# A change to a kernel

A Trainium2 kernel in raw Bass. Each change is traced through the code before it is run; then its result is given, and at the end why.

## The inputs

From the reference program:

~~~python
D_MODEL = 1024
BATCH = 1
SEQ = 512
DEPTH = 2
CTX_LEN = 256
GRID_W = 64
FOURIER_WIDTH = D_MODEL // 4
N_FOURIER_HEADS = 4
FOURIER_HEAD_DIM = FOURIER_WIDTH // N_FOURIER_HEADS
V_HEAD_DIM = 64
QK_NOPE_DIM = 64
QK_ROPE_DIM = 32
QK_HEAD_DIM = QK_NOPE_DIM + QK_ROPE_DIM
N_MLA_HEADS = (D_MODEL - FOURIER_WIDTH) // V_HEAD_DIM
MLA_WIDTH = N_MLA_HEADS * V_HEAD_DIM
Q_LORA_RANK = 384
KV_LORA_RANK = 128
MIX_WIDTH = FOURIER_WIDTH + MLA_WIDTH
IN_PROJ_WIDTH = FOURIER_WIDTH + Q_LORA_RANK + KV_LORA_RANK + QK_ROPE_DIM
D_FF = 2816
CONV_WIDTH = 3
ROPE_THETA = 10000.0
NORM_EPS = 1e-6
Q_BLOCK = 128
SOFTMAX_SCALE = QK_HEAD_DIM ** -0.5
N_MOD = 6
A_HEADS = 4
A_DK = 128
A_DV = 128
CONV_K = 4
B_HEADS = 4
B_DK = 128
B_DV = 128
CHUNK = 64
C_HEADS = 16
C_KV_HEADS = 4
C_GROUP = C_HEADS // C_KV_HEADS
C_HD = 64
WINDOW = 128
D_FF_2 = 4 * D_MODEL
PLE_DIM = 256
EPS = 1e-6
N_EVEN = (DEPTH + 1) // 2
N_ODD = DEPTH // 2
A_QK = A_HEADS * A_DK
A_V = A_HEADS * A_DV
def setup_inputs(seed=0):
    out = dict(first_inputs(seed))
    for name, value in second_inputs(seed + 1).items():
        if name != "x":
            out[name + "_2"] = value
    return out
def setup_inputs(seed=0):
    import zlib
    import numpy as np
    out = dict(_drawn_inputs(seed))
    spreads = {}
    factors = {'g_mix': 8.0,
     'b_fourier': 6.483,
     'g_q_a': 8.0,
     'g_kv_a': 8.0,
     'g_ffn': 4.046,
     'b_dw': 4.325,
     'i_bias_b_2': 200.0,
     'sinks_c_2': 2.7}
    for name, (base, spread) in spreads.items():
        noise = np.random.default_rng([zlib.crc32(name.encode()), seed]).standard_normal(out[name].shape)
        drawn = base * np.exp(spread * noise) if base else spread * noise
        out[name] = __import__('jax').numpy.asarray(drawn.astype(out[name].dtype))
    for name, factor in factors.items():
        out[name] = (out[name] * factor).astype(out[name].dtype)
    return out
~~~

## The kernel

This version passes the check below. Parts that the changes do not touch are left out, as marked.

~~~python
from contextlib import ExitStack, contextmanager
import numpy as np
import concourse.bass as bass
from concourse import mybir
from concourse.alu_op_type import AluOpType as ALU
ACT = mybir.ActivationFunctionType
F32 = mybir.dt.float32
I32 = mybir.dt.int32
AX = mybir.AxisListType.X
ds = bass.ds
P = 128
D = 1024
KT = D // P
NL, NC = 512, 256
# ... lines 15 to 24 left out
CHUNK = 64
# ... lines 26 to 33 left out
WSLOTS = 3
# ... lines 35 to 40 left out
    at, n = {}, 0
# ... lines 42 to 52 left out
        at[name] = n
        n += cols
    return at, n
COL, NV = vector_columns()
def shape_constants():
    parts = {}
# ... lines 59 to 65 left out
    parts["cos1"] = np.tile(np.cos(ang), (8, 1))
    parts["sin1"] = np.tile(np.concatenate([-np.sin(ang), np.sin(ang)]), (4, 1))
# ... lines 68 to 107 left out
    at, n = {}, 0
    for name, a in parts.items():
        at[name] = (n, a.shape[1])
        n += a.shape[1]
    return at, np.concatenate([np.asarray(a, np.float32) for a in parts.values()], 1)
# ... lines 113 to 120 left out
    for l, first in enumerate(([("projA", 16), ("projB", 16), ("outAB", 8)], [("qkv", 12), ("outC", 8)])):
# ... lines 122 to 134 left out
def tiles(a):
# ... lines 136 to 144 left out
    def up(self):
        assert self.base <= self.lane.raised < self.base + self.n
        self.lane.raised += 1
        return self.lane.sem, self.step
    def at(self, k):
        assert 0 < k <= self.n
        return self.lane.sem, self.step * (self.base + k)
class Tiles:
    def __init__(self, hi, lo):
        self.hi, self.lo = hi, lo
    def high(self, k):
        return self.hi.at(k + 1)
    def __call__(self, k):
        return self.lo.at(k + 1)
LANES = {"pe": 24, "act": 32, "dve": 42, "pool": 8, "dma": 10, "ada": 8}
class Core:
# ... lines 161 to 169 left out
        self.WHI = sb("WHI", WSLOTS * UN, dt=F32R)
        self.WLO = sb("WLO", WSLOTS * UN, dt=F32R)
        self.VEC = sb("VEC", NV)
        self.MOD = sb("MOD", DEPTH * NMOD * KT * 2)
        self.ONES = sb("ONES", P)
        self.ID = sb("ID", P)
        self.RS = sb("RS", W)
# ... lines 177 to 179 left out
        self.RC = sb("RC", 16)
# ... lines 181 to 185 left out
        self.PS = stack.enter_context(nc.psum_tensor("PS", [P, 8 * 512], F32))
# ... lines 187 to 190 left out
        self.units_done = sem("units_done")
        self.pos = self.fetched = self.hi_made = self.lo_made = 0
        self.bank_free = {}
# ... lines 194 to 197 left out
    def mark(self, engine, n=1):
        lanes = self.lanes[engine]
        self.turn[engine] += 1
        return Mark(lanes[self.turn[engine] % len(lanes)], n, 16 if engine in ("dma", "ada") else 1)
# ... lines 202 to 211 left out
    def room(self, n, dt=F32):
# ... lines 213 to 226 left out
        self.high = None
# ... lines 228 to 231 left out
    def bank(self, b, n=512, lo=0, p0=0, p1=P):
        return self.PS[p0:p1, 512 * b + lo:512 * b + lo + n]
    def x(self, k, lo=0, n=NL):
        return self.X[:, k * self.stride + lo:k * self.stride + lo + n]
    def h(self, k, lo=0, n=NL):
        return self.H[:, k * self.stride + lo:k * self.stride + lo + n]
    def ht(self, j, lo=0, n=NL):
# ... lines 239 to 244 left out
    def vec(self, name, j=0, n=1):
        a = COL[name] + j
        return self.VEC[:, a:a + n]
    def a(self, lo, n, p0=0, p1=P):
# ... lines 249 to 268 left out
def split_hi(c, act, upto):
    while c.hi_made < min(upto, len(c.order)):
# ... lines 271 to 273 left out
        if p >= WSLOTS:
            act.wait_ge(c.units_done, p - WSLOTS + 1)
        act.activation(c.WHI[:, w:w + UN], c.RING[:, r:r + UN], ACT.Copy).then_inc(c.w_hi, 1)
        c.hi_made += 1
def split_lo(c, dve, upto):
    while c.lo_made < min(upto, len(c.order)):
# ... lines 280 to 282 left out
        dve.tensor_tensor(c.WLO[:, w:w + UN], c.RING[:, r:r + UN], c.WHI[:, w:w + UN].bitcast(F32), ALU.subtract).then_inc(c.w_lo, 1)
# ... lines 284 to 286 left out
MIXED = 5
def accumulator(c, p, n, slots=3):
    if n <= NL:
        return [(c.bank(banks_of(p, n, slots)[0], n), 0, n)]
    first, second = banks_of(p, n, slots)
    return [(c.bank(first), 0, NL), (c.bank(second, n - NL), NL, n - NL)]
def banks_of(p, n, slots):
    if slots == MIXED:
        return [4 + p % 2] if n <= NL else [2 * (p % 2), 2 * (p % 2) + 1]
# ... lines 296 to 302 stand in the diff
    cols = lambda j: width(j) if width else n
    ks = order or list(range(kt))
    block = c.stage()
    @block.tensor
    def _(pe):
        def begin(j):
            p = pos + j
            for b in banks_of(p, cols(j), slots):
                for token in c.bank_free.get(b, ()):
                    pe.wait_ge(*token)
                c.bank_free[b] = [free(j)]
            pe.wait_ge(c.w_lo, p + 1)
        def products(j, k, which=range(3)):
# ... lines 316 to 322 stand in the diff
            if k == ks[-1] and z == 2:
                mm.then_inc(c.units_done, 1)
# ... lines 325 to 339 stand in the diff
                weave(pe, k)
            if after <= k < after + third:
                if k == after:
                    begin(group)
                products(group, k - after)
            if tick is not None and k % 2:
                tick(pe, 2)
        for j in range(group, count):
            if fill is not None:
                fill(pe, j)
            first = third if j == group else 0
# ... lines 351 to 356 stand in the diff
    def turns(eng, take, split, then):
        if before is not None:
            before(eng)
        split(c, eng, pos + WSLOTS)
        for j in range(count):
            if tick is not None and j != 1:
                tick(eng, KT)
            if soon is not None and eng is c.nc.vector:
                soon(eng, j)
            eng.wait_ge(c.units_done, pos + j + 1)
            if take is not None:
                take(eng, j, accumulator(c, pos + j, cols(j), slots))
# ... lines 369 to 373 left out
    def _(act):
        turns(act, scalar, split_hi, scalar2)
    @block.vector
    def _(dve):
        turns(dve, vector, split_lo, vector2)
    @block.sync
    def _(sp):
        if early is not None:
            early(sp)
        for j in range(count):
            fetch(c, sp, args, min(pos + j + 2 + WSLOTS, last + SLOTS))
            if supply is not None:
                supply(sp, j)
    assert c.lo_made + SLOTS >= c.fetched
    c.pos += count
class AdaSet:
    def __init__(self, c, args, ring, rows, l, s, bank, slots):
        self.c, self.ring, self.rows, self.l, self.s, self.bank = c, ring, rows, l, s, bank
        self.source = args["w_ada"]
        self.slots = slots
        self.landed = [c.mark("ada", 2) for _ in range(KT)]
        self.summed = c.mark("pe", KT)
        self.copied = c.mark("act")
        self.turned = c.mark("pe")
        self.done = c.mark("dve", 2)
    def fetch(self, sp, k, emptied=None):
        if emptied is not None:
            sp.wait_ge(*emptied)
        for g in range(2):
            sp.dma_start(self.ring[self.slots[k]][g],
                         self.source[(self.l * 6 + 2 * self.s + g) * KT + k]).then_inc(*self.landed[k].up())
    def step(self, pe, k):
        c = self.c
        if k == 0:
            for token in c.bank_free.get(self.bank, ()):
                pe.wait_ge(*token)
# ... lines 410 to 424 left out
    def add(self, dve):
        c = self.c
        dve.wait_ge(*self.turned.at(1))
        sums = c.bank(self.bank).rearrange("p (q j t) -> p j q t", q=4, j=4)
        bias = c.vec(f"b_ada{self.l}", 16 * self.s, 16).rearrange("p (j q a) -> p j q a", j=4, a=1)
# ... lines 430 to 436 left out
class Squares:
    def __init__(self, c, nk, n, size, gain=None, room=None):
        self.c, self.nk, self.n, self.size, self.gain, self.room = c, nk, n, size, gain, room
        self.total = c.RS[:, 0:n] if room is None else room[:, 0:n]
        self.at = NC if room is None else NC + 8
        self.squared = c.mark("act", nk)
        self.added = c.mark("dve", nk - 2)
        self.summed = c.mark("pe")
# ... lines 445 to 449 left out
    def square(self, act, k, source, ready, bias=None):
# ... lines 451 to 459 left out
    def add(self, dve, k):
# ... lines 461 to 463 left out
        total = self.total
        dve.tensor_tensor(total, total, self.place(k), ALU.add).then_inc(*self.added.up())
    def sums(self, pe, fill=None):
        if not self.made:
            self.totals(pe)
            if fill is not None:
                fill()
            self.last(pe)
        return self.summed.at(1)
    def totals(self, pe, fresh=True):
        c = self.c
        self.made = True
        for token in c.bank_free.get(7, ()):
            pe.wait_ge(*token)
        pe.wait_ge(*self.added.at(self.nk - 2))
        for t in range(self.n // P):
            pe.matmul(c.bank(7, 1, self.at + t), self.total[:, t * P:(t + 1) * P], c.ONES[:, 0:1], start=(fresh and t == 0), stop=False,
                      skip_group_check=True)
    def last(self, pe):
        c = self.c
        pe.wait_ge(*self.squared.at(self.nk))
        for t in range(self.n // P):
            mm = pe.matmul(c.bank(7, 1, self.at + t), self.place(self.nk - 1)[:, t * P:(t + 1) * P], c.ONES[:, 0:1], start=False,
                           stop=True, skip_group_check=True)
        mm.then_inc(*self.summed.up())
class TwoSquares:
    def __init__(self, first, second):
        self.first, self.second = first, second
        self.n, self.nk = first.n, first.nk
# ... lines 493 to 498 left out
class LateSquares:
    def __init__(self, c, nk, n, size):
        self.c, self.nk, self.n, self.size = c, nk, n, size
# ... lines 502 to 504 left out
    def square(self, act, k, source, ready, bias=None):
# ... lines 506 to 508 left out
        act.activation(self.c.sq(k, self.n), source, ACT.Square).then_inc(*self.squared.up())
    def sum_tile(self, pe, k):
        c = self.c
        if k == 0:
            for token in c.bank_free.get(7, ()):
                pe.wait_ge(*token)
# ... lines 515 to 520 left out
    def sums(self, pe):
        for k in range(self.given, self.nk):
            self.sum_tile(pe, k)
        return self.added.at(self.nk)
class MeanSquare:
    def __init__(self, c, squares):
        self.c, self.squares = c, squares
        self.taken = c.mark("dve", 2)
    def make(self):
        c = self.c
        summed = []
        block = c.stage()
        @block.tensor
        def _(pe):
            summed.append(self.squares.sums(pe))
            c.bank_free[7] = [self.taken.at(1)]
        @block.vector
        def _(dve):
            m = c.RC[:, 4:8]
            dve.wait_ge(*summed[0])
# ... lines 541 to 547 stand in the diff
    floored = c.mark("dve") if mean is not None else None
    n = squares.n
# ... lines 550 to 579 stand in the diff
            embedding.copy(act, 0)
        if mean is not None:
            act.wait_ge(*floored.at(1))
            act.activation(c.RC[:, 0:nt], c.RC[:, 0:nt], ACT.Sqrt).then_inc(*sqrt.up())
        else:
            act.wait_ge(*summed[0])
            act.activation(c.RC[:, 0:nt], c.bank(7, nt, NC), ACT.Sqrt, bias=c.EPSC[:, 0:1],
                           scale=1.0 / squares.size).then_inc(*sqrt.up())
        if ahead:
            split_hi(c, act, c.pos + WSLOTS)
    @block.vector
    def _(dve):
        if mean is not None:
            dve.wait_ge(*mean.taken.at(2))
            dve.wait_ge(*summed[0])
            dve.scalar_tensor_tensor(c.RC[:, 0:nt], c.bank(7, nt, NC), 1.0 / squares.size, c.RC[:, 4:4 + nt], ALU.mult,
                                     ALU.add).then_inc(*floored.up())
        dve.wait_ge(*sqrt.at(1))
        dve.reciprocal(c.RC[:, 8:8 + nt], c.RC[:, 0:nt]).then_inc(*rec.up())
        if ahead:
            split_lo(c, dve, c.pos + WSLOTS)
    return spread
def two_roots(c, squares, over):
    mean, sqrt, rec, spread = c.mark("dve", 3), c.mark("act"), c.mark("dve"), c.mark("pe", 2)
    summed = []
    block = c.stage()
    def idle_products(pe, count):
        b = banks_of(c.pos + 1, squares.n, 3)[0]
        for token in c.bank_free.get(b, ()):
            pe.wait_ge(*token)
        for _ in range(count):
            pe.matmul(c.bank(b, P), c.ONES[:], c.ID[:], start=True, stop=True)
    @block.tensor
    def _(pe):
# ... lines 614 to 621 left out
        for token in c.bank_free.get(6, ()):
            pe.wait_ge(*token)
        pe.wait_ge(*rec.at(1))
        for b in (6, 7):
# ... lines 626 to 628 left out
            mm.then_inc(*spread.up())
        c.bank_free[6] = c.bank_free[7] = [over]
    @block.scalar
    def _(act):
        act.wait_ge(*mean.at(3))
        act.activation(c.RC[:, 0:8], c.RC[:, 0:8], ACT.Sqrt).then_inc(*sqrt.up())
    @block.vector
    def _(dve):
        both, own = c.RC[:, 0:4], c.RC[:, 4:8]
        dve.wait_ge(*summed[0])
        dve.wait_ge(*summed[1])
        dve.tensor_scalar(own, c.bank(7, 4, NC), 1.0 / D, EPS, ALU.mult, ALU.add).then_inc(*mean.up())
        dve.wait_ge(*mean.at(1))
        dve.tensor_scalar(both, own, EPS, None, ALU.mult).then_inc(*mean.up())
        dve.wait_ge(*mean.at(2))
        dve.scalar_tensor_tensor(both, c.bank(7, 4, NC + 8), 1.0 / D, both, ALU.mult, ALU.add).then_inc(*mean.up())
        dve.wait_ge(*sqrt.at(1))
        dve.reciprocal(c.RC[:, 8:16], c.RC[:, 0:8]).then_inc(*rec.up())
# ... lines 647 to 664 stand in the diff
                o = xh[:, k * xw + a:k * xw + a + m]
                if shift is None:
                    ins = act.activation(o, place(k, a, m), ACT.Copy)
                else:
                    ins = act.activation(o, place(k, a, m), ACT.Identity, bias=shift(k, q))
            ins.then_inc(*hi.up())
    @block.vector
    def _(dve):
        def scale(k):
            if k >= 3:
                dve.wait_ge(*lo.at(k - 2))
            for q, a, m in parts:
                ins = dve.scalar_tensor_tensor(place(k, a, m), c.x(k, a, m), gain(k, q), root_of(c, a, m), ALU.mult, ALU.mult)
# ... lines 678 to 684 stand in the diff
                scale(k + 1)
            dve.wait_ge(*hi.at(k + 1))
            for q, a, m in parts:
                o = slice(k * xw + a, k * xw + a + m)
                if shift is None:
                    ins = dve.tensor_tensor(xl[:, o], place(k, a, m), xh[:, o].bitcast(F32), ALU.subtract)
# ... lines 691 to 696 stand in the diff
    nq = len(conds(squares.n))
    def prep(dve):
        if made is not None:
            dve.wait_ge(*made)
        for q in range(2):
            o = l * 2 * NMOD * KT + 2 * (part + 1) * KT + q
            dve.scalar_tensor_tensor(c.AV[:, q * KT:(q + 1) * KT], c.MOD[:, o:o + 2 * KT - 1:2], 1.0, c.vec(g, 0, KT),
                                     ALU.add, ALU.mult).then_inc(*gains.up())
        dve.wait_ge(*gains.at(2))
    return normalize(c, squares, lambda k, q: c.AV[:, q * KT + k:q * KT + k + 1], xp,
                     shift=lambda k, q: mod(c, l, part, k, q), prep=prep)
def pieces(c, source, xp, n, nk=KT):
    xh, xl, xw = xp
    hi, lo = c.mark("act", nk), c.mark("dve", nk)
    block = c.stage()
    @block.scalar
    def _(act):
        for k in range(nk):
            act.activation(xh[:, k * xw:k * xw + n], source(k, 0, n), ACT.Copy).then_inc(*hi.up())
    @block.vector
    def _(dve):
        for k in range(nk):
            dve.wait_ge(*hi.at(k + 1))
            q = slice(k * xw, k * xw + n)
            dve.tensor_tensor(xl[:, q], source(k, 0, n), xh[:, q].bitcast(F32), ALU.subtract).then_inc(*lo.up())
    return Tiles(hi, lo)
class Residual:
    def __init__(self, c, l, part, n, squares):
        self.c, self.l, self.part, self.n, self.squares = c, l, part, n, squares
        self.done = c.mark("dve", KT)
# ... lines 727 to 730 left out
        for q, (a, lo, m) in enumerate(acc):
# ... lines 732 to 737 left out
    def soon(self, dve, j):
        if self.squares is not None and j >= 2:
            self.squares.add(dve, j - 1)
def const(args, name, p=P):
    o, n = CAT[name]
    return args["consts"][0:p, o:o + n]
def ffn_up(c, args, l, n, xp, hidden, p0, m, ready, emptied, hooks):
    hh, hl, hw = hidden
    parts = conds(n)
# ... lines 747 to 749 left out
    gate, product, hi, lo_done = c.mark("act", m), c.mark("dve", m), c.mark("act", m), c.mark("dve", m)
# ... lines 751 to 756 left out
        for a, lo, w in acc:
# ... lines 758 to 775 left out
        for a, lo, w in acc:
# ... lines 777 to 780 left out
        for a, lo, w in acc:
# ... lines 782 to 789 left out
    def vector2(dve, j):
        i = j // 2
        if j % 2:
            dve.wait_ge(*hi.at(i + 1))
            q = slice(i * hw, i * hw + n)
            dve.tensor_tensor(hl[:, q], sg(i, 0, n), hh[:, q].bitcast(F32), ALU.subtract).then_inc(*lo_done.up())
        hooks.vector2(dve, j)
    linear(c, args, xp, KT, 2 * m, n, ready, lambda j: right.at(j + 1), scalar, vector, scalar2, vector2, fill=hooks.fill,
           supply=hooks.supply, early=hooks.early)
    return Tiles(hi, lo_done)
class Hooks:
    def __init__(self, sets, turn, count, first):
        self.sets, self.base, self.count, self.first = sets, turn, count, first
    def at(self, j, kinds):
        t = self.base + j - 3
        i, k = t // 10, t % 10
        return (self.sets[i], k) if 0 <= t and i < len(self.sets) and k in kinds else (None, 0)
# ... lines 807 to 817 left out
    def vector2(self, dve, j):
        ada, k = self.at(j, (9,)) if j >= 2 else (None, 0)
        if ada is not None:
            ada.add(dve)
    def supply(self, sp, j):
# ... lines 823 to 829 left out
    def early(self, sp):
# ... lines 831 to 835 left out
def ffn1(c, args, l, n, ready, xp, squares):
    with c.pair(n) as hidden, ExitStack() as stack:
# ... lines 838 to 842 left out
        else:
            room = stack.enter_context(c.room(3 * NL))
            squares = TwoSquares(squares, Squares(c, KT, n, D, gain=lambda k: c.vec("g_final", k), room=room))
        full = lambda k: (c.units_done, c.pos)
        first = c.pos + 2
# ... lines 848 to 878 left out
class TileNorm:
    def __init__(self, c, tiles_of, n, size, gain, factor, eps, at):
        self.c, self.tiles_of, self.n, self.size, self.gain = c, tiles_of, n, size, gain
        self.scale, self.eps, self.at = 1.0 / (size * factor * factor), eps, at
        nk = self.nk = len(tiles_of)
        self.squared, self.added = c.mark("act", nk), c.mark("pe", nk)
        self.sqrt, self.rec, self.spread, self.done = c.mark("act"), c.mark("dve"), c.mark("pe"), c.mark("dve", nk)
    def square(self, act, k, ready, emptied=None):
# ... lines 887 to 900 left out
    def root(self, act):
        nt = self.n // P
        act.wait_ge(*self.added.at(self.nk))
        act.activation(self.c.RC[:, 0:nt], self.c.bank(7, nt, NC), ACT.Sqrt, bias=self.eps, scale=self.scale).then_inc(*self.sqrt.up())
    def invert(self, dve):
        nt = self.n // P
# ... lines 907 to 910 left out
        for token in c.bank_free.get(6, ()):
# ... lines 912 to 917 left out
        c.bank_free[6] = c.bank_free[7] = [self.done.at(self.nk)]
# ... lines 919 to 925 left out
def in_proj(c, args, l, ready, xp, sets, qnorm, knorm):
    pr = A1["PROJ"]
    nq = W if l == 0 else NL
    done = c.mark("act", 7)
# ... lines 930 to 934 left out
        for a, lo, n in acc:
# ... lines 936 to 967 left out
    def vector2(dve, j):
        if j == 2:
            knorm.invert(dve)
        if j == 3:
            knorm.apply(dve)
        if j == 5:
            qnorm.invert(dve)
        if j == 6 and sets:
            sets[0].add(dve)
    def supply(sp, j):
# ... lines 978 to 982 left out
    linear(c, args, xp, KT, 7, W, ready, lambda j: done.at(j + 1), scalar, None, scalar2, vector2, width=width, fill=fill,
           supply=supply, slots=2 if l == 0 else MIXED, ahead=False)
    if sets:
        block = c.stage()
        @block.tensor
        def _(pe):
            sets[1].step(pe, 15 % KT)
            sets[1].turn(pe)
        @block.scalar
        def _(act):
            sets[1].copy(act)
        @block.vector
        def _(dve):
            sets[1].add(dve)
# ... lines 997 to 1001 left out
def mix_heads(c, args, l, proj_done, qnorm, knorm, xp, qh, kh, early, ada_done):
# ... lines 1003 to 1011 left out
    xh, xl, xw = xp
    steps = [(2 * p + z, i, 0 if i < 4 else NL, W if i < 4 else NC) for p in range(6) for i in range(tiles_q) for z in range(2)]
# ... lines 1014 to 1023 left out
    summed, v_out_a, v_out_d = c.mark("pe", 6), c.mark("act", 3), c.mark("dve", 3)
# ... lines 1025 to 1032 left out
    mixed, four = c.mark("pe", 2), c.mark("act", 2)
    scores, neg, probs, sums, normed = c.mark("pe", n_steps), c.mark("dve", n_steps), c.mark("act", n_steps), c.mark("dve", n_steps), c.mark("pool", n_steps)
    turned, pt_a, pt_v = c.mark("pe", n_steps), c.mark("act", n_steps), c.mark("dve", n_steps)
    o, o_out = c.mark("pe", n_steps // 2), c.mark("act", 6 * (1 + (l == 0)))
    hi, lo_out = c.mark("act", KT), c.mark("dve", KT)
    parts = 1 + (l == 0)
    NEG, SUM, REC = st, st + 72, st + 144
    first = (0, W, 2 * W)[c.pos % WSLOTS]
# ... lines 1041 to 1061 left out
    block = c.stage()
# ... lines 1063 to 1154 left out
        pe.matmul(c.bank(7, NL, p1=DROPE), c.a(A1["SWAP"], DROPE, 0, DROPE), c.a(pr + 6 * W, NL, 0, DROPE),
                  start=True, stop=True).then_inc(*swapped.up())
# ... lines 1157 to 1368 left out
        dve.tensor_tensor(t1, c.bank(7, NL, p1=DROPE), c.a(A1["SIN"], NL, 0, DROPE), ALU.mult).then_inc(*turned_k.up())
# ... lines 1370 to 1417 left out
    def _(pool):
        for kind, j in items:
            if kind == "score":
                n = steps[j][3]
                pool.wait_ge(*sums.at(j + 1))
                x = probs_at(j, 0, n)
                pool.tensor_scalar(x, x, c.a(REC + j % 8, 1), 1.0, ALU.mult, ALU.mult).then_inc(*normed.up())
# ... lines 1425 to 1448 left out
def chain_ab(c, args, xp, ready, made, stream, xo):
# ... lines 1450 to 1467 left out
    both = lambda j: c.a(SPARE + 2 * j * NL, 2 * NL, 0, NH2)
    small = lambda lo, n: c.a(o["SMALL"] + lo, n, 0, NH2)
    bias = lambda j: c.VEC[0:NH2, COL["rowb"] + j:COL["rowb"] + j + 1]
# ... lines 1471 to 1475 left out
    root = lambda j, n=16: c.a(o["ROOT"] + 16 * j, n)
# ... lines 1477 to 1500 left out
    mixed = lambda k: tile("OA", k) if k < 4 else tile("QB", k - 4)
# ... lines 1502 to 1574 left out
        last = lambda r: by_chunk(row4(r))[:, :, CHUNK - 1:CHUNK]
# ... lines 1576 to 1623 left out
        squared, summed = marks[0], marks[1]
# ... lines 1625 to 1681 left out
        def product(i):
            lv, h = LEVELS[i]
            b = 2 + i % 2
            own(pe, (b,), y_out.at(i + 1))
            pe.wait_ge(*bt.at(4 + i + 1))
            pe.wait_ge(*(t0.at(h + 1) if lv == 1 else t_new.at(i - 3)))
            for n in range(NCH):
                mm = pe.matmul(small_bank(b, n), cell("BT", i % 2, n), cell("T", h, n), start=True, stop=True)
            mm.then_inc(*y.up())
# ... lines 1691 to 1856 left out
        act.activation(root(0), c.bank(7, 16), ACT.Sqrt, scale=1.0, bias=c.EPSC[:, 0:1]).then_inc(*stat["K"][2].up())
# ... lines 1858 to 1892 left out
        act.activation(root(4), c.bank(7, 16), ACT.Sqrt, scale=1.0 / P, bias=c.EPSC[:, 0:1]).then_inc(*a_stat[2].up())
# ... lines 1894 to 1931 left out
        act.activation(root(2), c.bank(7, 16), ACT.Sqrt, scale=float(P), bias=c.EPSC[:, 2:3]).then_inc(*stat["Q"][2].up())
# ... lines 1933 to 1938 left out
    def apply(dve, marks, name, h, b, gain=None, times=None, done=None):
# ... lines 1940 to 2109 left out
    block = c.stage()
    @block.sync
    def _(sp):
        sp.wait_ge(c.units_done, c.pos)
        lv, causal = CAT["lv0"][0], CAT["causal"][0]
        for p in range(2):
            q = slice(p * CHUNK, p * CHUNK + CHUNK)
            sp.dma_start(c.a(o["MASK"], CHUNK, q.start, q.stop),
                         args["consts"][q, causal + q.start:causal + q.stop]).then_inc(*loaded.up())
            sp.dma_start(c.a(o["LV"], 6 * CHUNK, q.start, q.stop).rearrange("p (l c) -> p l c", c=CHUNK),
                         args["consts"][q, lv:lv + 6 * P].rearrange("p (l c) -> p l c", c=P)[:, :, q]).then_inc(*loaded.up())
# ... lines 2121 to 2140 left out
    def tick(eng, n=1):
        name = "pe" if eng is c.nc.tensor else "act" if eng is c.nc.scalar else "dve"
        for _ in range(n):
            advance(name, eng)
    def supply(sp, j):
# ... lines 2146 to 2149 left out
    linear(c, args, xp, KT, len(AB_UNITS), NL, ready, free, scalar, vector, scalar2, vector2, supply=supply, tick=tick, slots=2)
    @block.tensor
    def _(pe):
        while advance("pe", pe):
            pass
    @block.scalar
    def _(act):
        while advance("act", act):
            pass
    @block.vector
    def _(dve):
        while advance("dve", dve):
            pass
# ... lines 2163 to 2171 left out
        ready, made, stream = final_norms(c, squares, xp)
        done = chain_ab(c, args, xp, ready, made, stream, xo)
        squares = mix_out(c, args, xo, lambda k: done.at(OUT_ORDER.index(k) + 1), c.h, order=OUT_ORDER)
    c.high = None
    return squares
C_UNITS = (8, 9, 10, 11) + tuple(range(8))
# ... lines 2178 to 2185 left out
def place_c(j):
    o = A3
    return o["Q"] + j * NL if j < 8 else o["K"] + (j - 8) * (NL + P) + P if j < 10 else o["VT"] + (j - 10) * NL
class Steps:
# ... lines 2190 to 2194 left out
    def until(self, name, tick):
        while self.clock[name] < tick:
# ... lines 2197 to 2202 left out
        return more
    def finish(self, name, eng):
        while self.advance(name, eng):
            pass
    def tick(self, eng, n=1):
# ... lines 2208 to 2214 stand in the diff
    c1 = 6.28125
    c2 = float(np.float32(np.floor((two_pi - c1) * 2 ** 21) / 2 ** 21))
    c3 = float(two_pi - c1 - c2)
    magic = float(1.5 * 2 ** 23)
    NK = 8 * P
    MAX, NEG, SUM, SINK, REC = range(5)
    sink_of = [h for g in range(2) for j in range(4) for h in (8 * g + j, 8 * g + 4 + j)]
    place = lambda i: c.a(place_c(8 + i if i < 2 else i - 2), NL)
# ... lines 2223 to 2231 left out
    put = c.mark("act", 12)
    swapped, sined, cosined, roped = c.mark("pe", 10), c.mark("dve", 10), c.mark("pool", 10), c.mark("dve", 10)
    v_turned, v_put = c.mark("pe", 2), c.mark("dve", 2)
    scores, masked, top, neg = c.mark("pe", 8), c.mark("dve", 16), c.mark("dve", 16), c.mark("dve", 16)
    sink, probs, summed, rec = c.mark("act", 16), c.mark("act", 16), c.mark("dve", 16), c.mark("dve", 16)
    normed, turned, pt_a, pt_v = c.mark("pool", 16), c.mark("pe", 16), c.mark("act", 16), c.mark("dve", 16)
# ... lines 2238 to 2244 stand in the diff
                pe.wait_ge(*token)
            c.bank_free[b] = list(tokens)
    def swap(pe, i):
        own(pe, (2,), sined.at(i + 1))
        pe.wait_ge(*put.at(i + 1 if i < 2 else i + 3))
        if i == 0:
            pe.wait_ge(*loaded.at(3))
        pe.matmul(c.bank(2), partner, place(i), start=True, stop=True).then_inc(*swapped.up())
# ... lines 2253 to 2283 left out
    def pe_chain(pe):
# ... lines 2285 to 2287 left out
        for i in range(2):
            yield from steps.until("pe", 26 + 4 * i)
            own(pe, (3,), v_put.at(i + 1))
            pe.wait_ge(*put.at(3 + i))
# ... lines 2292 to 2312 left out
        act.activation(col(SINK, a), col(NEG, a), ACT.Exp, bias=c.vec("sink", sink_of[a])).then_inc(*sink.up())
# ... lines 2314 to 2371 left out
    def dve_chain(dve):
# ... lines 2373 to 2393 left out
        dve.tensor_scalar(sin, sin, c.vec("sign"), None, ALU.mult).then_inc(*tables.up())
# ... lines 2395 to 2403 left out
        for t in range(10):
# ... lines 2405 to 2410 left out
            if t >= 2:
                dve.wait_ge(*high.at(t - 1))
                q = slice((t - 2) * NL, (t - 1) * NL)
                dve.tensor_tensor(xl[:, q], c.bank(3), xh[:, q].bitcast(F32), ALU.subtract).then_inc(*low.up())
# ... lines 2415 to 2428 left out
    steps = Steps(c, pe=pe_chain, act=act_chain, dve=dve_chain)
    block = c.stage()
    @block.sync
    def _(sp):
        sp.wait_ge(c.w_lo, c.pos)
        for dst, src in ((partner, const(args, "swap32")), (c.a(o["MASK"], NK), const(args, "window")),
                         (tmp(0).bitcast(I32), args["positions"])):
            sp.dma_start(dst, src).then_inc(*loaded.up())
    @block.gpsimd
    def _(pool):
        for i in range(11):
            if i < 10:
                pool.wait_ge(*put.at(i + 1 if i < 2 else i + 3))
# ... lines 2442 to 2444 left out
                    pool.wait_ge(*roped.at(i - 1))
                pool.tensor_tensor(own_part(i), place(i), cos, ALU.mult).then_inc(*cosined.up())
            for a in (2 * i - 6, 2 * i - 5) if i >= 3 else ():
                pool.wait_ge(*rec.at(a + 1))
# ... lines 2449 to 2458 stand in the diff
        with c.room(2 * KT * NL, F32R) as heads:
# ... lines 2460 to 2467 stand in the diff
def block1(c, args):
    squares = Squares(c, KT, W, D)
    for l in range(DEPTH):
        n = W if l == 0 else NL
        early = c.mark("dma", 5)
        c.border = A1["HIGH"]
        with c.room(A1["HIGH"]) as c.low:
            with c.pair(W) as xp, ExitStack() as rooms:
                sets = []
                if l == 0:
                    ring, rows = rooms.enter_context(c.room(2 * ADA_STEPS * UN)), rooms.enter_context(c.room(512))
                    sets = begin(c, args, squares, ring, rows[:], early)
                else:
                    block = c.stage()
                    @block.sync
                    def _(sp):
                        sp.wait_ge(c.units_done, c.pos)
                        load_early(c, args, l, sp, early)
# ... lines 2486 to 2495 left out
        squares = Squares(c, KT, n, D)
# ... lines 2497 to 2506 left out
def begin(c, args, squares, room, rows, early):
# ... lines 2508 to 2513 left out
    block = c.stage()
    @block.sync
    def _(sp):
        sp.dma_start(c.VEC[:], args["vecs"]).then_inc(*loaded.up())
        sp.dma_start(c.ID[:], const(args, "ident")).then_inc(*loaded.up())
# ... lines 2519 to 2533 left out
    def _(dve):
        dve.memset(c.SC[:], 0.0).then_inc(*zero.up())
        dve.memset(c.ONES[:], 1.0).then_inc(*ones.up())
        dve.memset(c.EPSC[:, 0:1], EPS).then_inc(*ones.up())
        dve.memset(c.EPSC[:, 1:2], EPS / (SCALE1 * SCALE1)).then_inc(*ones.up())
        dve.memset(c.EPSC[:, 2:3], P * EPS).then_inc(*ones.up())
        for k in range(1, KT - 1):
            squares.add(dve, k)
        split_lo(c, dve, WSLOTS)
        sets[0].add(dve)
    @block.scalar
    def _(act):
        act.wait_ge(*loaded.at(2))
        act.wait_ge(*ones.at(4))
        act.wait_ge(*zero.at(1))
        act.activation(c.SC[:].rearrange("p (k a) -> p k a", a=32)[:, :, 0:2],
                       c.vec("c", 0, 2 * KT).rearrange("p (k a) -> p k a", a=2), ACT.Silu).then_inc(*silu.up())
        for k in range(KT):
            squares.square(act, k, c.x(k, 0, W), x_loaded[k // 4].at(1))
        split_hi(c, act, WSLOTS)
        sets[0].copy(act)
    @block.tensor
    def _(pe):
        pe.wait_ge(*silu.at(1))
        pe.wait_ge(*ones.at(4))
        for k in range(KT):
            sets[0].step(pe, k)
            if k == KT - 3:
                squares.sums(pe)
        sets[0].turn(pe)
    return sets
FINAL_ORDER = (5, 6, 7, 0, 1, 2, 3, 4)
def final_norms(c, squares, xp):
    gains, made = c.mark("dve"), c.mark("dve", KT)
    spread = []
    def prep(dve):
# ... lines 2570 to 2575 left out
    def _(dve):
        split_lo(c, dve, c.pos + WSLOTS)
# ... lines 2578 to 2584 left out
def mix_out(c, args, xp, ready, dst, bias=None, steps=None, order=None):
# ... lines 2586 to 2595 left out
    def soon(dve, j):
        if j >= 2:
            squares.add(dve, j - 1)
    weave, rest, slots = None, None, 3
    if steps is not None:
        slots = 2
        def weave(pe, k):
# ... lines 2603 to 2606 left out
        def rest(eng):
# ... lines 2608 to 2613 left out
    linear(c, args, xp, KT, KT, NL, ready, lambda j: done.at(j + 1), scalar, None, scalar2, before=rest, weave=weave,
           slots=slots, order=order, soon=soon)
    return squares
def add_normed(c, squares, gain, dst, xp, mean=None, up=None, embedding=None):
    scaled, added = c.mark("dve", KT), c.mark("dve", KT)
    hi, lo = c.mark("act", KT), c.mark("dve", KT)
    spread = root(c, squares, scaled.at(KT), mean, True, embedding)
    block = c.stage()
    xh, xl, xw = xp
    @block.vector
    def _(dve):
        def scale(k):
# ... lines 2626 to 2643 left out
    def _(act):
        for k in range(KT):
            act.wait_ge(*added.at(k + 1))
            act.activation(xh[:, k * xw:k * xw + NL], c.x(k), ACT.Copy,
                           scale=1.0 if up is None else c.vec(up, k)).then_inc(*hi.up())
            if embedding is not None and k != 2:
                embedding.copy(act, k + 1 if k < 2 else k)
    return Tiles(hi, lo)
class Embedding:
# ... lines 2653 to 2657 left out
    def product(self, pe, m):
# ... lines 2659 to 2672 left out
def ffn2(c, args, l, squares, mixed, last):
    with c.pair(NL) as xp, c.pair(NL) as hidden, c.room(4 * NL) as room, c.room(2 * D) as wp, c.room(2 * NL) as pl, \
# ... lines 2675 to 2680 left out
        mean = MeanSquare(c, inside)
# ... lines 2682 to 2684 left out
        def _(sp):
            sp.wait_ge(c.units_done, c.pos)
            sp.dma_start(wp[:], args["wple"][l]).then_inc(*loaded.up())
            sp.dma_start(pl[:], args["ple"][l]).then_inc(*loaded.up())
        full = lambda k: (c.units_done, c.pos)
        lo_x = ready
        for p, m in ffn_parts(32):
            relu, made, hi, lo = c.mark("act", m), c.mark("dve", m), c.mark("act", m), c.mark("dve", m)
# ... lines 2693 to 2695 left out
            def scalar(act, j, acc):
                if j >= 4:
                    act.wait_ge(*lo.at(j - 3))
                act.activation(re(j), acc[0][0], ACT.Relu).then_inc(*relu.up())
            def vector(dve, j, acc):
                dve.wait_ge(*relu.at(j + 1))
                dve.tensor_tensor(re(j), acc[0][0], re(j), ALU.mult).then_inc(*made.up())
            def scalar2(act, j):
                act.wait_ge(*made.at(j + 1))
                if j == 0:
                    act.wait_ge(c.units_done, emptied)
                act.activation(hh[:, j * hw:j * hw + NL], re(j), ACT.Copy).then_inc(*hi.up())
                if p == 0 and j < KT:
                    inside.square(act, j, c.x(j), lo_x(KT - 1))
            def vector2(dve, j):
                dve.wait_ge(*hi.at(j + 1))
                q = slice(j * hw, j * hw + NL)
                dve.tensor_tensor(hl[:, q], re(j), hh[:, q].bitcast(F32), ALU.subtract).then_inc(*lo.up())
                if p == 0 and 2 <= j < KT:
                    inside.add(dve, j - 1)
# ... lines 2716 to 2727 left out
            def add(dve, j):
                if squares is not None and j >= 2:
                    squares.add(dve, j - 1)
            linear(c, args, hidden, m, KT, NL, Tiles(hi, lo), lambda j: done.at(j + 1), None, take, square, soon=add)
            if p == 0:
# ... lines 2733 to 2743 stand in the diff
            embedding.product(pe, k + 3)
    def scalar(act, j, acc):
        if j >= 2:
            act.wait_ge(*done.at(j - 1))
        act.activation(sg(j), acc[0][0], ACT.Sigmoid).then_inc(*sig.up())
    def vector(dve, j, acc):
        dve.wait_ge(*sig.at(j + 1))
        dve.wait_ge(*embedding.copied.at(j + 1))
        dve.tensor_tensor(sg(j), sg(j), embedding.e(j), ALU.mult).then_inc(*prod.up())
        dve.wait_ge(*prod.at(j + 1))
        dve.tensor_tensor(c.x(j), c.x(j), sg(j), ALU.add).then_inc(*done.up())
# ... lines 2755 to 2760 stand in the diff
    def supply(sp, j):
        if last:
            sp.wait_ge(*done.at(j + 1))
# ... lines 2764 to 2775 stand in the diff
    for name, n in stages():
        first[name] = at
        at += n
    out = []
    for name, n in stages():
        if name == "projA":
            out += [-1 if kind == "gates" else first["proj" + kind] + t for kind, t in AB_UNITS]
        elif name != "projB":
            out += [first[name] + t for t in (IN_UNITS if name in ("in0", "in1") else C_UNITS if name == "qkv" else range(n))]
# ... lines 2785 to 2793 left out
def lay_out(x, c, ctx, c_ctx, w_ada, b_ada, g_mix, w_in, w_fourier, b_fourier, g_q_a, w_q_b, g_kv_a, w_kv_b, w_out,
# ... lines 2795 to 2800 left out
    def put(name, v):
# ... lines 2802 to 2827 left out
    put("inv_freq", np.tile(INV32, 4))
# ... lines 2829 to 2880 left out
~~~

## The check

Each version is built for the chip and then run in the instruction-level simulator with its race detector on. The run must end, and the outputs must be finite and agree with the reference within bounds. A version can fail by a data race, a semaphore race, a deadlock, NaN or inf, wrong values, a read of memory that it has not written, or a refusal by the build. The simulator fills memory that was never written with NaN and refuses most reads of bytes that still belong to an earlier tile. The race detector takes semaphore waits and drains, with what follows from them, as order. Queue order serves between TensorE's matmuls and transposes, except in the row-tile case below; on another engine it does not order a compute instruction's write after an earlier compute instruction's read, whatever the distance. It also counts as data races, when nothing orders them, two engines on one PSUM bank and 32-partition quadrant, reads included; two matmuls from different row tiles of one tiling mode into one bank and quadrant; and two Pool instructions in which different Q7 cores both read or both write the same 16 partitions, the cores being counted from each operand's start partition. A wait on an engine's compute instruction covers its earlier compute instructions. Most reads of SBUF or PSUM bytes last written under another tensor's name are refused, padding included.

## Change 1, to the kernel above

~~~diff
--- before.py
+++ after.py
@@ -296,7 +296,7 @@
     return [p % (2 if slots == 2 else 4)] if n <= NL else [2 * (p % slots), 2 * (p % slots) + 1]
 def linear(c, args, x, kt, count, n, ready, free, scalar=None, vector=None, scalar2=None, vector2=None, width=None,
            group=2, fill=None, before=None, supply=None, weave=None, slots=3, tick=None, third=0, order=None,
-           early=None, ahead=True, soon=None, after=1):
+           early=None, ahead=True, soon=None, after=1, raw=None):
     xh, xl, xw = x
     pos = c.pos
     last = pos + (count + WSLOTS if ahead else count)
@@ -316,7 +316,8 @@
             p = pos + j
             w = slice((p % WSLOTS) * UN + k * P, (p % WSLOTS) * UN + k * P + P)
             for z in which:
-                wt, xt = ((c.WHI, xh), (c.WLO, xh), (c.WHI, xl))[z]
+                h, l = raw[0:2] if raw is not None and j < group else (xh, xl)
+                wt, xt = ((c.WHI, h), (c.WLO, h), (c.WHI, l))[z]
                 for acc, lo, q in accumulator(c, p, cols(j), slots):
                     mm = pe.matmul(acc, wt[:, w], xt[:, k * xw + lo:k * xw + lo + q],
                                    start=(k == ks[0] and z == 0), stop=(k == ks[-1] and z == 2))
@@ -325,15 +326,16 @@
         for j in range(group):
             begin(j)
         for k in ks:
-            if isinstance(ready, Tiles):
-                pe.wait_ge(*ready.high(k))
+            first = raw[2] if raw is not None else ready
+            if isinstance(first, Tiles):
+                pe.wait_ge(*first.high(k))
                 for j in range(group):
                     products(j, k, range(2))
-                pe.wait_ge(*ready(k))
+                pe.wait_ge(*first(k))
                 for j in range(group):
                     products(j, k, range(2, 3))
             else:
-                pe.wait_ge(*ready(k))
+                pe.wait_ge(*first(k))
                 for j in range(group):
                     products(j, k)
             if weave is not None:
@@ -351,6 +353,8 @@
             if not first:
                 begin(j)
             for k in ks[first:]:
+                if raw is not None and j == group:
+                    pe.wait_ge(*ready(k))
                 products(j, k)
                 if tick is not None and k % 2:
                     tick(pe, 2)
@@ -541,7 +545,7 @@
             dve.tensor_scalar(m, c.bank(7, 4, NC), 1.0 / D, EPS, ALU.mult, ALU.add).then_inc(*self.taken.up())
             dve.wait_ge(*self.taken.at(1))
             dve.scalar_tensor_tensor(m, m, EPS, m, ALU.mult, ALU.mult).then_inc(*self.taken.up())
-def root(c, squares, over, mean=None, ahead=False, embedding=None, gap=4):
+def root(c, squares, over, mean=None, ahead=False, embedding=None, gap=4, parts=None):
     if isinstance(squares, TwoSquares):
         return two_roots(c, squares, over)
     sqrt, rec, spread = c.mark("act"), c.mark("dve"), c.mark("pe")
@@ -550,30 +554,45 @@
     nt = n // P
     summed = []
     block = c.stage()
-    @block.tensor
-    def _(pe):
-        b = banks_of(c.pos + 1, n, 3)[0]
-        for token in c.bank_free.get(b, ()):
-            pe.wait_ge(*token)
-        def idle_products(count):
-            for _ in range(count):
-                pe.matmul(c.bank(b, P), c.ONES[:], c.ID[:], start=True, stop=True)
-        summed.append(squares.sums(pe, lambda: embedding.product(pe, 0) if embedding is not None else idle_products(gap)))
-        idle_products(4)
+    def total(pe):
+        squares.totals(pe)
+        squares.last(pe)
+    def spread_out(pe):
         for token in c.bank_free.get(6, ()):
             pe.wait_ge(*token)
         pe.wait_ge(*rec.at(1))
         for t in range(nt):
-            out = c.bank(6, P, t * P) if t < 4 else c.bank(7, P, (t - 4) * P)
-            mm = pe.matmul(out, c.RC[:, 8 + t:9 + t].broadcast_to([P, P]), c.ID[:], start=True, stop=True)
+            mm = pe.matmul(c.bank(6, P, t * P), c.RC[:, 8 + t:9 + t].broadcast_to([P, P]), c.ID[:], start=True, stop=True)
         mm.then_inc(*spread.up())
-        if embedding is None:
-            idle_products(8)
-        else:
-            embedding.product(pe, 1)
-            embedding.product(pe, 2)
-        c.bank_free[6] = [over]
-        c.bank_free[7] = [over] if nt > 4 else [sqrt.at(1)]
+        c.bank_free[6], c.bank_free[7] = [over], [sqrt.at(1)]
+    if parts is None:
+        @block.tensor
+        def _(pe):
+            b = banks_of(c.pos + 1, n, 3)[0]
+            for token in c.bank_free.get(b, ()):
+                pe.wait_ge(*token)
+            def idle_products(count):
+                for _ in range(count):
+                    pe.matmul(c.bank(b, P), c.ONES[:], c.ID[:], start=True, stop=True)
+            summed.append(squares.sums(pe, lambda: embedding.product(pe, 0) if embedding is not None else idle_products(gap)))
+            idle_products(4)
+            for token in c.bank_free.get(6, ()):
+                pe.wait_ge(*token)
+            pe.wait_ge(*rec.at(1))
+            for t in range(nt):
+                out = c.bank(6, P, t * P) if t < 4 else c.bank(7, P, (t - 4) * P)
+                mm = pe.matmul(out, c.RC[:, 8 + t:9 + t].broadcast_to([P, P]), c.ID[:], start=True, stop=True)
+            mm.then_inc(*spread.up())
+            if embedding is None:
+                idle_products(8)
+            else:
+                embedding.product(pe, 1)
+                embedding.product(pe, 2)
+            c.bank_free[6] = [over]
+            c.bank_free[7] = [over] if nt > 4 else [sqrt.at(1)]
+    else:
+        summed.append(squares.summed.at(1))
+        parts += [total, spread_out]
     @block.scalar
     def _(act):
         if embedding is not None:
@@ -647,18 +666,21 @@
     return spread
 def root_of(c, lo, n):
     return c.bank(6, n) if lo == 0 else c.bank(7, n)
-def normalize(c, squares, gain, xp, shift=None, keep=None, prep=None, over=None, keep_spread=None, gap=4):
+def normalize(c, squares, gain, xp, shift=None, keep=None, prep=None, over=None, keep_spread=None, gap=4, pe_parts=None, between=None, rooted=None):
     n, nk = squares.n, squares.nk
     parts = conds(n)
     scaled, hi, lo = c.mark("dve", nk), c.mark("act", nk), c.mark("dve", nk)
     xh, xl, xw = xp
-    spread = root(c, squares, over or scaled.at(nk), gap=gap)
+    spread = root(c, squares, over or scaled.at(nk), ahead=pe_parts is not None, gap=gap, parts=pe_parts)
     if keep_spread is not None:
         keep_spread.append(spread)
     block = c.stage()
     place = keep or (lambda k, a, m: c.ht(k % 3, a, m))
     @block.scalar
     def _(act):
+        if rooted is not None:
+            act.wait_ge(*spread.at(1))
+            act.activation(c.RS[:, 0:n], c.bank(6), ACT.Copy).then_inc(*rooted.up())
         for k in range(nk):
             act.wait_ge(*scaled.at(k + 1))
             for q, a, m in parts:
@@ -678,7 +700,7 @@
             ins.then_inc(*scaled.up())
         if prep is not None:
             prep(dve)
-        dve.wait_ge(*spread.at(1))
+        dve.wait_ge(*(spread if rooted is None else rooted).at(1))
         scale(0)
         for k in range(nk):
             if k + 1 < nk:
@@ -691,6 +713,8 @@
                 else:
                     ins = dve.scalar_tensor_tensor(xl[:, o], place(k, a, m), shift(k, q), xh[:, o].bitcast(F32), ALU.add, ALU.subtract)
             ins.then_inc(*lo.up())
+            if between is not None:
+                between(dve, k)
     return Tiles(hi, lo)
 def modulated(c, l, g, part, squares, xp, made):
     gains = c.mark("dve", 2)
@@ -2208,7 +2232,7 @@
         name = [e for e in self.programs if self.engines[e] is eng][0]
         for _ in range(n):
             self.advance(name, eng)
-def chain_c(c, args, xp, ready, xh, xl):
+def chain_c(c, args, xp, ready, xh, xl, raw, evened, parts):
     o = A3
     scale = float(HD2 ** -0.5)
     two_pi = 2 * np.pi
@@ -2238,7 +2262,16 @@
     values, high, low = c.mark("pe", 8), c.mark("act", 8), c.mark("dve", 8)
     def scalar(act, j, acc):
         u = C_UNITS[j]
-        act.activation(c.a(place_c(u), NL), acc[0][0], ACT.Identity, bias=c.vec("b_qkv", u)).then_inc(*put.up())
+        source = acc[0][0]
+        if j < 2:
+            act.wait_ge(*evened.at(j + 1))
+            source = c.a(place_c(u), NL)
+        act.activation(c.a(place_c(u), NL), source, ACT.Identity, bias=c.vec("b_qkv", u)).then_inc(*put.up())
+    def roots(pe, k):
+        if k == 1:
+            parts[0](pe)
+        if k == 4:
+            parts[1](pe)
     def own(pe, banks, *tokens):
         for b in banks:
             for token in c.bank_free.get(b, ()):
@@ -2449,10 +2482,11 @@
                 for j in range(4):
                     ins = pool.tensor_scalar(s(a, j * 256, 256), s(a, j * 256, 256), col(REC, a, j, 1), 1.0, ALU.mult, ALU.mult)
                 ins.then_inc(*normed.up())
-    linear(c, args, xp, KT, 12, NL, ready, lambda j: put.at(j + 1), scalar, tick=steps.tick, slots=2)
+    linear(c, args, xp, KT, 12, NL, ready, lambda j: evened.at(j + 1) if j < 2 else put.at(j + 1), scalar, tick=steps.tick, slots=2,
+           raw=raw, weave=roots)
     return Tiles(high, low), steps
 FFN2_EMB = 2 * KT * NL * 2 + 4 * NL + 2 * D + 2 * NL
-def mixer_c(c, args, squares):
+def mixer_c(c, args, squares, tiles):
     with c.room(FFN2_EMB), c.room(KT * NL) as sums:
         y = lambda k: sums[:, k * NL:(k + 1) * NL]
     with c.pair(NL) as xp:
@@ -2460,8 +2494,15 @@
             xl, xh = heads[:, 0:KT * NL], heads[:, KT * NL:2 * KT * NL]
         with c.room(A3["END"]) as c.high:
             c.border = 0
-            ready = normalize(c, squares, lambda k, q: c.vec("gain10", k), xp, gap=9)
-            done, steps = chain_c(c, args, xp, ready, xh, xl)
+            evened, rooted, parts = c.mark("dve", 2), c.mark("act"), []
+            def even(dve, k):
+                if k == 4:
+                    for j in range(2):
+                        dve.wait_ge(c.units_done, c.pos + j + 1)
+                        dve.tensor_tensor(c.a(place_c(C_UNITS[j]), NL), accumulator(c, c.pos + j, NL, 2)[0][0], c.RS[:, 0:NL],
+                                          ALU.mult).then_inc(*evened.up())
+            ready = normalize(c, squares, lambda k, q: c.vec("gain10", k), xp, pe_parts=parts, between=even, rooted=rooted)
+            done, steps = chain_c(c, args, xp, ready, xh, xl, tiles, evened, parts)
             squares = mix_out(c, args, (xh, xl, NL), done, y, "b_o", steps)
     c.high = None
     return squares, y
@@ -2733,11 +2774,12 @@
                 mean.make()
         embedding = Embedding(c, wp, pl, emb, loaded)
         ready = add_normed(c, squares, f"gain{l}3", y, xp, mean=mean, embedding=embedding)
-        return gated_embedding(c, args, xp, ready, embedding, room, last)
-def gated_embedding(c, args, xp, ready, embedding, room, last):
+        return gated_embedding(c, args, xp, ready, embedding, room, last, None if last else hidden)
+def gated_embedding(c, args, xp, ready, embedding, room, last, ahead):
     sig, prod, done = c.mark("act", KT), c.mark("dve", KT), c.mark("dve", KT)
     stored = c.mark("dma", KT) if last else None
     squares = None if last else Squares(c, KT, NL, D)
+    hi, lo = c.mark("act", KT), c.mark("dve", KT)
     sg = lambda j: room[:, (j % 2) * NL:(j % 2 + 1) * NL]
     def rest(pe, k):
         if k + 3 < KT:
@@ -2755,6 +2797,14 @@
     def scalar2(act, j):
         if squares is not None:
             squares.square(act, j, c.x(j), done.at(j + 1))
+        if ahead is not None:
+            act.activation(ahead[0][:, j * NL:(j + 1) * NL], c.x(j), ACT.Copy, scale=c.vec("gain10", j)).then_inc(*hi.up())
+    def vector2(dve, j):
+        if ahead is not None:
+            q = slice(j * NL, (j + 1) * NL)
+            dve.wait_ge(*hi.at(j + 1))
+            dve.scalar_tensor_tensor(ahead[1][:, q], c.x(j), c.vec("gain10", j), ahead[0][:, q].bitcast(F32), ALU.mult,
+                                     ALU.subtract).then_inc(*lo.up())
     def soon(dve, j):
         if squares is not None and j >= 2:
             squares.add(dve, j - 1)
@@ -2764,12 +2814,12 @@
             sp.dma_start(args["out_dram"][:, j * NL:(j + 1) * NL], c.x(j)).then_inc(*stored.up())
             if j == KT - 1:
                 sp.wait_ge(*stored.at(KT))
-    linear(c, args, xp, KT, KT, NL, ready, lambda j: sig.at(j + 1), scalar, vector, scalar2, weave=rest, supply=supply, soon=soon)
-    return squares
+    linear(c, args, xp, KT, KT, NL, ready, lambda j: sig.at(j + 1), scalar, vector, scalar2, vector2, weave=rest, supply=supply, soon=soon)
+    return squares, ahead and (ahead[0], ahead[1], Tiles(hi, lo))
 def block2(c, args, squares):
     squares = mixer_ab(c, args, squares)
-    squares = ffn2(c, args, 0, squares, c.h, False)
-    squares, mixed = mixer_c(c, args, squares)
+    squares, tiles = ffn2(c, args, 0, squares, c.h, False)
+    squares, mixed = mixer_c(c, args, squares, tiles)
     ffn2(c, args, 1, squares, mixed, True)
 def in_order():
     first, at = {}, 0
~~~

### Trace

1. The hunks in order.
- `linear` gains `raw`; units `j < group` multiply `raw[0:2]` in place of `xh, xl`; the group loop waits on `raw[2]`; unit `j == group` waits on `ready(k)`.
- `root` gains `parts`; with it the PE block is not issued, and `total` (bank 7) and `spread_out` (bank 6) are handed out; `summed` becomes `squares.summed.at(1)`.
- `normalize` gains `pe_parts`, `between`, `rooted`; ACT copies bank 6 to `c.RS`; DVE waits on `rooted`; `ahead` is true, so `split_hi` and `split_lo` run in `root`.
- `chain_c`: ACT's `scalar` reads SBUF for `j < 2` after `evened`; `roots` weaves `parts[0]` at k = 1 and `parts[1]` at k = 4; banks of units 0, 1 are freed by `evened`.
- `mixer_c`: `even` at k = 4 writes accumulator times `c.RS` into `place_c(C_UNITS[j])`.
- `ffn2`, `gated_embedding`, `block2`: `hidden` of layer 0 receives `x * gain10` as hi and lo parts and is returned as `tiles`.

2. Does the arithmetic hold? Units 0, 1 form `W·(g·x)`. The root varies by token, the column of the accumulator, so multiplying by `c.RS[:, 0:NL]` afterwards gives `W·(g·x·r)`, and ACT then adds `b_qkv`. Bank 6 holds the reciprocal root broadcast over partitions, 4 blocks of 128 columns, `nt = 4`. The sum matches the old one. The slices use `xw`, the stride of `xp = c.pair(NL)`, and the writer uses `j * NL`; `pair` is left out, so the equality of `xw` and 512 is not printed.

3. Who writes `hidden`, and is the write ordered after its old readers? The last readers are the matmuls of the final down-projection `linear`. ACT's `turns` waits `eng.wait_ge(c.units_done, pos + j + 1)` before its callbacks, a PE token later than those matmuls. DVE waits `hi.at(j + 1)`, which follows from it. ACT reads `c.x(j)` after `squares.square(act, j, c.x(j), done.at(j + 1))`; the body of `square` is left out, and `ready` is the token it is given. DVE's read of `c.x(j)` follows `hi`. With `last` true, `ahead` is `None`, nothing is written and `ahead and (...)` is `None`.

4. Is there a cycle of waits in `mixer_c`? PE order: `begin(0)`, `begin(1)` need `w_lo >= pos + 1, pos + 2`. The previous `linear` and the `split_lo(c, dve, c.pos + WSLOTS)` in `root` both split coming units, but the latter stands behind `dve.wait_ge(*sqrt.at(1))`, which needs `summed`, which PE raises only at k = 1. The deciding question is whether the previous `linear` already split units `pos`, `pos + 1`. Its `turns` opens with `split(c, eng, pos + WSLOTS)`, and `last = pos + count + WSLOTS` when `ahead` shows lookahead of three units; lines 369 to 373 are left out. Slot reuse needs `units_done >= p - 2`: unit `pos + 1` needs `pos - 1`, unit `pos + 2` needs `pos`, both met within the previous `linear`. No cycle follows from the printed lines.

5. The chain onward: PE k = 0, 1 on `raw[2]` tokens, already raised; `total` waits `added.at(6)` and `squared.at(8)`, raises `summed`; ACT Sqrt raises `sqrt`; DVE reciprocal raises `rec`; PE at k = 4 raises `spread`; ACT copy raises `rooted`; DVE `scale(0)`. PE finishes k = 5..7 without waiting on DVE, so `units_done` reaches `pos + 1`, `pos + 2`. `even` then runs at k = 4 and raises `evened` to 2. `begin(2)` waits `evened.at(1)`, then `ready(0..7)`. ACT finishes its eight `hi` before `turns`, which waits `evened`. Every wait has an earlier producer.

6. PSUM. With `slots=2`, `banks_of` gives `p % 2`: banks 0 and 1. DVE reads bank `pos % 2` after `units_done >= pos + 1`; PE next writes it in unit 2 after `evened.at(1)`. Unit 3 waits `evened.at(2)`. ACT no longer touches those banks for `j < 2`. Bank 6: PE writes, ACT reads after `spread`, DVE reads after `rooted`, so ACT and DVE do not meet there. Bank 7: `start=True` clears only bank 7's bits, so the open groups in banks 0, 1 keep theirs (the Trainium skill, PSUM — Partial Sum Buffer, puts the zero region at the output's bank). ACT's read follows `summed`.

7. `c.RS`. It is `squares.total`, read by PE in `totals`; ACT's overwrite waits `spread`, a later PE instruction, which covers those reads. DVE's earlier `add` writes precede `totals` through `added`. DVE's read in `even` follows `rooted`. The next writer, the squares of `mix_out`, comes after `put`, which follows `evened`.

8. `even` writes `place_c(8)` and `place_c(9)` in `c.high`. These are `o["K"] + P` and `o["K"] + NL + 2P`. ACT reads and rewrites them after `evened.at(j + 1)`. But the write now comes while PE's reads of `raw` are just done: `units_done >= pos + 1` for j = 0 does not cover unit 1's last product at k = 7, which still reads `raw[1]`. This matters only if the bytes overlap, the question of step 9.

9. Where does `hidden` lie once `ffn2` returns? It is opened in `with c.pair(NL) as xp, c.pair(NL) as hidden, ...` and that block ends at `return`. `mixer_c` then opens `c.pair(NL) as xp` and `c.room(A3["END"]) as c.high`. The code uses open-and-close rooms to place tensors by position (`with c.room(FFN2_EMB), c.room(KT * NL) as sums`), and `FFN2_EMB` lists two pairs of `2 * KT * NL` = 8192 columns first. So the first pair takes columns 0 to 8191 and `hidden` 8192 to 16383. In `mixer_c`, `xp` retakes the first pair, and both `heads` and `c.high` begin at 8192, over `hidden`.

10. Is the read of `raw` then under the right name? The bytes were last written through `hidden`, and PE reads them through `hidden`. A refusal needs a write under `c.high` before the read. The candidates are the sync block of `chain_c` and `even`. The sync block waits only `sp.wait_ge(c.w_lo, c.pos)`, and then DMAs `c.a(o["MASK"], NK)` and `tmp(0)` into `c.high`. That token says DVE split unit `pos - 1`; it is reached during `gated_embedding`. It orders the DMAs neither after the ACT and DVE writes of `hidden` nor after PE's reads of `raw` in units `pos`, `pos + 1`.

11. Do these places fall in the first 8192 columns of `c.high`? `A3` is left out. `heads` fills exactly those columns, under another name, while Q, K and `MASK` are live; `xl` and `xh` are written for eight tiles during the chain that still uses the mask. That suggests the live places lie above or are staged against `heads`. The order `xl, xh = heads[:, 0:KT*NL], heads[:, KT*NL:]` suggests a staged overlap. The printed lines do not decide it.

12. Weighing. No wait cycle, PSUM conflict or value error follows from printed lines. The open risk is the reuse of `hidden` after its room closes: the DMAs behind `sp.wait_ge(c.w_lo, c.pos)` are unordered against the writes and reads of `hidden`, the `even` write for j = 0 is unordered against unit 1's last product, and `c.high` starts on those bytes by the positional layout. No new wait was added for them. The forecast is a data race there, with a pass if `A3` keeps those places clear.

Verdict before the run: it fails with a data race (chance of passing: 42 in 100).

### Result

The version passed the check.

## Why change 1 passed

A near version failed with a data race:

~~~text
PsumBankConflict: PSUM bank conflict (core 0): Activation READ(PS) and the earlier DVE READ(PS) both use PSUM bank 6, partitions 0-31, and nothing orders them: the earlier instruction is DVE instruction #1900 and engine Activation is only synchronized with DVE instructions through #1897.
[cut]
~~~

From that version to this one:

~~~diff
--- before.py
+++ after.py
@@ -701,5 +701,5 @@
         if prep is not None:
             prep(dve)
-        dve.wait_ge(*spread.at(1))
+        dve.wait_ge(*(spread if rooted is None else rooted).at(1))
         scale(0)
         for k in range(nk):
@@ -2498,5 +2498,4 @@
             def even(dve, k):
                 if k == 4:
-                    dve.wait_ge(*rooted.at(1))
                     for j in range(2):
                         dve.wait_ge(c.units_done, c.pos + j + 1)
~~~

The easiest place to break was PSUM bank 6. After `spread`, the change gives it two readers: ACT's new `act.activation(c.RS[:, 0:n], c.bank(6), ACT.Copy)` and DVE's `scale(k)`, which reads `root_of(c, a, m)`, bank 6 for `lo == 0`. The rule is that two engines on one bank and 32-partition quadrant need order, reads included. The check states it, and the Trainium skill (PSUM — Partial Sum Buffer) reports a collision error on trn2 for ScalarE reading against VectorE reading.

The line that keeps it right is `dve.wait_ge(*(spread if rooted is None else rooted).at(1))`. The copy raises `rooted`, so all eight `scale` reads follow it.

The near version had `dve.wait_ge(*spread.at(1))` there and waited on `rooted` only inside `even`, at k = 4, after `scale(0)` to `scale(5)`. Both engines then start from the same `spread`. The message names an Activation read of bank 6 unordered against DVE #1900, with ACT synchronized only through #1897; the message gives no source lines, but the printed pair that it fits is the copy and `scale(0)` or `scale(1)`, since DVE's wait on `hi.at(1)` covers the copy from there on. The passing version drops the wait in `even`, since the earlier one on the same engine already covers the read of `c.RS`.

Before the change ACT did not read bank 6 in `normalize`, so `spread` sufficed. The pass shows nothing about the chip (not run).

The trace in hindsight. Step 6 closed the real risk: "DVE reads after `rooted`". The forecast went wrong by resting on step 9, which the run neither confirms nor refutes: "both `heads` and `c.high` begin at 8192, over `hidden`". That assumes how `room` and `pair` allocate, and their bodies are left out, as is `A3`. Step 11 admitted "The printed lines do not decide it", yet step 12 put `c.high` on those bytes "by the positional layout" and forecast a race, though it allowed a pass if `A3` kept the places clear. The printed lines showed no failure, so they supported a pass. The run reported no race on `hidden`.

The places of `MASK`, `partner`, `tmp(0)` and `o["K"]` were never shown.

Step 4 cites `last` as split lookahead; in the printed lines `last` bounds only `fetch`, and whether it also bounds the split is not shown, as lines 369 to 373 of `turns` are left out. Step 6's "banks 0 and 1" agrees with `p % 2`.

To carry over. When a change adds a second engine reading a PSUM bank and 32-partition quadrant that another engine already reads, check that one reader waits on the other's completion token, or is otherwise ordered after it, before its first access, not only on the matmul that filled the bank. A suspected overlap that rests on an unprinted allocator should not outweigh what the printed waits close.
